# A change to a kernel

A Trainium2 kernel in raw Bass for eight cores. Each change is traced through the code before it is run; then its result is given, and at the end why.

## The inputs

From the reference program:

~~~python
D_MODEL = 1024
BATCH = 32
SEQ = 256
DEPTH = 1
DEC_BATCH = 8
DEC_SEQ = 4096
PAST_LEN = 512
GRID_W = 64
D_RNN = 1024
RNN_HEADS = 16
RNN_HEAD_DIM = D_RNN // RNN_HEADS
CONV_W = 4
CONV_LEFT = 2
LRU_C = 8.0
D_GMLP = 1024
GMLP_GROUPS = 8
GMLP_GROUP_DIM = D_GMLP // GMLP_GROUPS
CHUNK = 128
D_FF = 2816
N_MOD = 9
EPS = 1e-6
IN_COLS = 2 * D_RNN + 2 * D_GMLP + 2 * D_MODEL
IN_SPLITS = (D_RNN, 2 * D_RNN, 2 * D_RNN + D_GMLP, 2 * D_RNN + 2 * D_GMLP,
             2 * D_RNN + 2 * D_GMLP + D_MODEL)
kernel_name = "hybrid_rglru_gmlp_diffusion_step"
def setup_inputs(seed: int = 0) -> dict:
    key = jax.random.key(seed)
    ks = jax.random.split(key, 40)
    nrm = lambda k, shape, s: jax.random.normal(k, shape, jnp.float32) * s
    gain = lambda k, shape: 1.0 + 0.02 * jax.random.normal(k, shape, jnp.float32)
    L = DEPTH
    a0 = jax.random.uniform(ks[18], (L, 2, D_RNN), jnp.float32, 0.9, 0.999)
    return {
        "x_prompt": nrm(ks[0], (BATCH, SEQ, D_MODEL), 1.0),
        "x_sample": nrm(ks[1], (DEC_BATCH, DEC_SEQ, D_MODEL), 1.0),
        "state_rnn_fwd": nrm(ks[2], (DEC_BATCH, DEPTH, D_RNN), 1.0),
        "state_rnn_bwd": nrm(ks[3], (DEC_BATCH, DEPTH, D_RNN), 1.0),
        "c": nrm(ks[4], (DEC_BATCH, D_MODEL), 1.0),
        "c_ctx": nrm(ks[5], (D_MODEL,), 1.0),
        "w_mod": nrm(ks[6], (L, D_MODEL, N_MOD * D_MODEL), D_MODEL ** -0.5),
        "b_mod": nrm(ks[7], (L, N_MOD * D_MODEL), 0.02),
        "norm1": gain(ks[8], (L, D_MODEL)),
        "norm2": gain(ks[9], (L, D_MODEL)),
        "norm3": gain(ks[10], (L, D_MODEL)),
        "ff1_gate": nrm(ks[11], (L, D_MODEL, D_FF), D_MODEL ** -0.5),
        "ff1_up": nrm(ks[12], (L, D_MODEL, D_FF), D_MODEL ** -0.5),
        "ff1_down": nrm(ks[13], (L, D_FF, D_MODEL), D_FF ** -0.5),
        "w_in": nrm(ks[14], (L, D_MODEL, IN_COLS), D_MODEL ** -0.5),
        "conv_w": nrm(ks[15], (L, CONV_W, D_RNN), CONV_W ** -0.5),
        "conv_b": nrm(ks[16], (L, D_RNN), 0.02),
        "w_r": nrm(ks[17], (L, 2, RNN_HEADS, RNN_HEAD_DIM, RNN_HEAD_DIM), RNN_HEAD_DIM ** -0.5),
        "b_r": nrm(ks[19], (L, 2, D_RNN), 0.02),
        "w_i": nrm(ks[20], (L, 2, RNN_HEADS, RNN_HEAD_DIM, RNN_HEAD_DIM), RNN_HEAD_DIM ** -0.5),
        "b_i": nrm(ks[21], (L, 2, D_RNN), 0.02),
        "lam": jnp.log(a0 / (1.0 - a0)),
        "gmlp_norm": gain(ks[22], (L, D_GMLP)),
        "w_s": nrm(ks[23], (L, GMLP_GROUPS, CHUNK, CHUNK), CHUNK ** -0.5),
        "b_s": gain(ks[24], (L, GMLP_GROUPS, CHUNK)),
        "w_br": nrm(ks[25], (L, D_RNN, D_MODEL), D_RNN ** -0.5),
        "w_bg": nrm(ks[26], (L, D_GMLP, D_MODEL), D_GMLP ** -0.5),
        "w_out": nrm(ks[27], (L, D_MODEL, D_MODEL), D_MODEL ** -0.5),
        "ff2_gate": nrm(ks[28], (L, D_MODEL, D_FF), D_MODEL ** -0.5),
        "ff2_up": nrm(ks[29], (L, D_MODEL, D_FF), D_MODEL ** -0.5),
        "ff2_down": nrm(ks[30], (L, D_FF, D_MODEL), D_FF ** -0.5),
        "norm_f": gain(ks[31], (D_MODEL,)),
    }
~~~

## The kernel

This version passes the check below. Parts that the changes do not touch are left out, as marked.

~~~python
import contextlib
import math
import numpy as np
import concourse.bass as bass
import concourse.mybir as mybir
from concourse.bass_utils import run_bass_kernel_spmd
F32 = mybir.dt.float32
BF16 = mybir.dt.bfloat16
I32 = mybir.dt.int32
AF = mybir.ActivationFunctionType
ALU = mybir.AluOpType
D = 1024
DFF = 2816
NJ = DFF // 128
# ... lines 15 to 21 stand in the diff
R_CW, R_CB, R_BR, R_BI, R_LAM, R_SF, R_SB = 128, 160, 168, 184, 200, 216, 224
class Lazy:
    def __init__(self, vb, f):
        self.vb = vb
        self.f = f
    def get(self):
        return self.f(self.vb.b)
# ... lines 29 to 34 left out
def res(x):
    return x.get() if isinstance(x, Lazy) else x
class Prog:
    ENG = ("pe", "act", "dve", "pool", "sp")
# ... lines 39 to 46 left out
    def add(self, eng, emit, reads=(), writes=(), dma=False, dur=0.1, tbl=None, cost=0.0, vbs=()):
# ... lines 48 to 83 left out
        self.ops.append(dict(eng=eng, emit=emit, dma=dma, deps=deps, dur=dur, tbl=tbl, cost=cost, vbs=vbs, t=self.now, i=i,
                             grp=g, first=g is not None and self.first))
    def schedule(self, nbanks, lat, pe_lat, dma_lat, switch, bias):
# ... lines 87 to 108 left out
        def at(e, i):
# ... lines 110 to 127 left out
        while len(order) < n:
# ... lines 129 to 146 left out
            t0, e = best
# ... lines 148 to 166 left out
            dur = op["dur"]
# ... lines 168 to 183 left out
            if op["dma"]:
                st = max(end, dma_free)
# ... lines 186 to 210 left out
    def build(self, nc, stack, dma_ring):
# ... lines 212 to 227 left out
        for i, op in enumerate(ops):
# ... lines 229 to 231 left out
            for d in sorted(op["deps"], reverse=True):
# ... lines 233 to 243 left out
                waits.append(d)
# ... lines 245 to 302 left out
        def _(e):
            run("sp", e)
def build_nc():
    nc = bass.Bass("TRN2", target_bir_lowering=False)
    P = Prog()
    def din(name, shape):
        return nc.dram_tensor(name, list(shape), F32, kind="ExternalInput").ap()
    def dout(name, shape):
        return nc.dram_tensor(name, list(shape), F32, kind="ExternalOutput").ap()
    def dscr(name, shape, dt):
        return nc.dram_tensor(name, list(shape), dt, kind="Internal").ap()
# ... lines 314 to 321 left out
    stb_d = dout("stb", [128, 32])
    PIECES = {"mod": (18, 4096), "gu1": (11, 4096), "wd1": (8, 2816), "wx": (2, 4096), "wg": (2, 4096),
              "wv": (2, 4096), "wu": (2, 4096), "f1": (4, 4096), "f2": (4, 4096), "wo": (2, 4096),
              "gu2": (11, 4096), "wd2": (8, 2816)}
    WSRC = {k: din("w_" + k, [n, 128, m]) for k, (n, m) in PIECES.items()}
    WSCR = {k: dscr("s_" + k, [n, 128, m], BF16) for k, (n, m) in PIECES.items() if k != "mod"}
    XA = dscr("XA", [NT, 128, 4096], F32)
# ... lines 329 to 334 stand in the diff
    with contextlib.ExitStack() as top:
        INFO = {}
        cur = [16640]
        def al(name, shape, dt, at=None):
            n = int(np.prod(shape[1:])) * (2 if dt == BF16 else 4)
            off = cur[0] if at is None else at
            if at is None:
                cur[0] += (n + GR - 1) // GR * GR
            h = nc.alloc_sbuf_tensor_at(name, list(shape), dt, offset=off)
            INFO[h[:].name] = (off, 2 if dt == BF16 else 4)
            return h
        PS = top.enter_context(nc.psum_tensor("PS", [128, 8, 512], F32))
        psname = PS[:].name
        def keys(ap):
            if isinstance(ap, Lazy):
                return [("vb", ap.vb.i)]
            st = ap.ap
            row = st[0][0]
            lo = hi = ap.offset % row
            for step, n in st[1:]:
                d = step * (n - 1)
                if d < 0:
                    lo += d
                else:
                    hi += d
            base, sz = INFO[ap.name]
            return range((base + lo * sz) // GR, (base + hi * sz + sz - 1) // GR + 1)
        def ks(*aps):
            out = []
            for a in aps:
                if a is not None and not isinstance(a, (int, float)):
                    out.extend(keys(a))
            return out
        def vbs(*aps):
# ... lines 369 to 379 left out
        def bank(v):
            return Lazy(v, lambda b: PS[:, b, :])
        def bankc(v, lo, hi):
            return Lazy(v, lambda b: PS[:, b, lo:hi])
        def mm(out, pairs, rd, start=True, stop=True, claim=(), before=None):
            def emit(e):
# ... lines 386 to 394 left out
        def act(out, in_, func, bias=None, scale=None, accum=None, claim=()):
            def emit(e):
                kw = {}
                if bias is not None:
                    kw["bias"] = bias
                if scale is not None:
                    kw["scale"] = scale
                if accum is not None:
                    kw["accum_out"] = accum
                return e.activation(out=out, in_=res(in_), func=func, **kw)
            P.add("act", emit, ks(in_, bias, scale), ks(out, accum, *claim), dur=0.17 + 0.00085 * cols(out) + (0.1 if bias is not None else 0.0),
                  tbl=TSET[func], vbs=vbs(in_))
        def tt(eng, out, in0, in1, op):
            P.add(eng, lambda e: e.tensor_tensor(out=out, in0=res(in0), in1=res(in1), op=op), ks(in0, in1), ks(out),
                  dur=0.15 + 0.00104 * cols(out), vbs=vbs(in0, in1))
        def ts(eng, out, in0, s1, s2, op0, op1=None):
            if op1 is None:
                P.add(eng, lambda e: e.tensor_scalar(out=out, in0=res(in0), scalar1=s1, scalar2=None, op0=op0), ks(in0, s1), ks(out),
                      dur=0.15 + 0.0008 * cols(out), vbs=vbs(in0))
            else:
                P.add(eng, lambda e: e.tensor_scalar(out=out, in0=res(in0), scalar1=s1, scalar2=s2, op0=op0, op1=op1),
                      ks(in0, s1, s2), ks(out), dur=0.15 + 0.0008 * cols(out), vbs=vbs(in0))
        def stt(out, in0, scalar, in1, op0, op1):
            P.add("dve", lambda e: e.scalar_tensor_tensor(out=out, in0=res(in0), scalar=scalar, in1=res(in1), op0=op0, op1=op1),
                  ks(in0, scalar, in1), ks(out), dur=0.18 + 0.0011 * cols(out), vbs=vbs(in0, in1))
        def cp(eng, out, in_):
            P.add(eng, lambda e: e.tensor_copy(out=out, in_=res(in_)), ks(in_), ks(out), dur=0.12 + 0.0005 * cols(out), vbs=vbs(in_))
        def memset(eng, ap, val):
            P.add(eng, lambda e: e.memset(ap, val), (), ks(ap), dur=0.1 + 0.0005 * cols(ap))
        ISSUE = {"sp": 0.08, "act": 0.08, "pool": 0.9}
        def dcost(ap, scale):
            sz = 2 if ap.dtype == BF16 else 4
            n = 1
            for _, m in ap.ap:
                n *= m
# ... lines 430 to 436 stand in the diff
        XM = al("XM", [128, 8, 512], BF16)
        HM = al("HM", [128, 8, 512], BF16)
        YG = al("YG", [128, 8, 512], BF16)
        ZB = al("ZB", [128, 8, 512], BF16)
        SQ = al("SQ", [128, 8, 512], BF16)
        NW = 4
        WR = [al("WR%d" % i, [128, 4096], BF16) for i in range(NW)]
        off = lambda t: INFO[t[:].name][0]
        hoff = [cur[0], cur[0] + NJ * 1024]
        H = [al("H%d" % i, [128, NJ, 512], BF16) for i in range(2)]
        M2 = [al("M2%d" % i, [128, 8, 512], F32, at=hoff[i]) for i in range(2)]
        VN = [al("VN%d" % i, [128, 4, D], BF16, at=hoff[i]) for i in range(2)]
        UT = [al("UT%d" % i, [128, 512], F32, at=hoff[0] + 8192 + 2048 * i) for i in range(4)]
        soff = cur[0]
        cur[0] = soff + 25344
        class Pool:
            def __init__(self, tag, spec):
                self.r = {}
                for nm, (n, cols, dt, at) in spec.items():
                    sz = cols * (2 if dt == BF16 else 4)
                    self.r[nm] = [al("%s%s%d" % (tag, nm, i), [128, cols], dt, at=at + sz * i) for i in range(n)]
                self.i = {nm: 0 for nm in spec}
            def get(self, nm):
                i = self.i[nm]
                self.i[nm] = i + 1
                return self.r[nm][i % len(self.r[nm])]
        o = hoff[1]
        PF = Pool("F", {"TH": (8, 520, F32, o), "TI": (8, 520, F32, o + 16640), "BB": (3, 520, F32, o + 33280),
                        "XC": (3, 520, F32, o + 39520), "XCB": (2, 528, BF16, o + 45760), "HF": (3, 512, F32, o + 39520)})
        assert o + 47872 <= cur[0]
# ... lines 467 to 479 stand in the diff
        NTMP = 4
        TMP = [al("TMP%d" % i, [128, 512], F32) for i in range(NTMP)]
        BD = al("BD", [128, 2, 2, 8, 128], BF16)
        GVB = al("GVB", [128, D], F32)
        WST = al("WST", [128, 8, 128], BF16)
        BSH = al("BSH", [2, 8, 128], BF16)
# ... lines 486 to 494 left out
        ONES = al("ONES", [128, 128], BF16)
# ... lines 496 to 510 left out
        def temp():
            t = TMP[tcnt[0] % NTMP]
            tcnt[0] += 1
            return t
# ... lines 515 to 523 left out
        def piece(kind, idx, first=False):
# ... lines 525 to 543 left out
        def mod_group(i, slots=None, stage=None):
            b = nb()
            for h in range(2):
# ... lines 547 to 560 left out
                def emit(e, w=w, h=h):
# ... lines 562 to 577 left out
        def norm_sq(xg, hh):
            act(SQ[:, 4 * hh:4 * hh + 4, :], xg[:, 4 * hh:4 * hh + 4, :], AF.Square)
        def norm_mm():
            b = nb()
            mm(bank(b), [(ONES[:], SQ[:, m, :]) for m in range(8)], [SQ[:], ONES[:]])
            return b
        rcnt = [0]
        def norm_rs(b, rs):
            rcnt[0] += 1
            P.grp, P.first = ("R", rcnt[0]), True
            act(rs[:], bank(b), AF.Ln, bias=EPSC[:, 0:1], scale=1.0 / D)
            P.first = False
            act(rs[:], rs[:], AF.Exp, scale=-0.5)
            P.grp = None
        def norm_apply(t, xg, k, rs, out, m, tm=None):
            c_ = cond(t)
            tm = temp() if tm is None else tm
            stt(tm[:], xg[:, m, :], NS[:, c_, k, m:m + 1], rs[:], ALU.mult, ALU.mult)
            act(out[:, m, :], tm[:], AF.Identity, bias=sh_ap(c_, k, m))
        def pos_add(t, xg, m):
            if t >= 8:
                return
            v = xg[:, m, :].rearrange("p (a b) -> p a b", b=64)
            if m < 4:
                tv = TAB[:, m, 8 * t:8 * t + 8].unsqueeze(2).broadcast_to([128, 8, 64])
            else:
                tv = TAB[:, m - 4, :].unsqueeze(1).broadcast_to([128, 8, 64])
            tt("dve", v, v, tv, ALU.add)
        def ff_gu(which, tiles, first):
            hold = {}
            def step(j):
                if j % 2 == 0:
                    hold["w"] = piece("gu%d" % which, j // 2, first)
                w = hold["w"]
                jj = j % 2
                for (xm, h) in tiles:
                    bg = nb()
                    bu = nb()
                    wv = w[:].rearrange("p (a k n) -> p a k n", a=2, k=8)
                    sg = temp()
                    for (b, a) in ((bg, 0), (bu, 1)):
                        mm(bank(b), [(wv[:, a, kc, jj * 128:(jj + 1) * 128], xm[:, kc, :]) for kc in range(8)], [w[:], xm[:]],
                           claim=(sg[:],) if a == 0 else (), before=bg if a == 1 else None)
                    act(sg[:], bank(bg), AF.Silu)
                    tt("dve", h[:, j, :], sg[:], bank(bu), ALU.mult)
            return [(3.45 * len(tiles), lambda j=j: step(j)) for j in range(NJ)]
        def ff_d(which, tiles, first):
            def step(m):
                w = piece("wd%d" % which, m, first)
                for (t, xg, h) in tiles:
                    b = nb()
                    cut = NJ - 3 if m == 0 else NJ
                    mm(bank(b), [(w[:, j * 128:(j + 1) * 128], h[:, j, :]) for j in range(cut)],
                       [w[:, 0:2816], h[:, 0:cut, :]], stop=(cut == NJ))
                    if cut < NJ:
                        mm(bank(b), [(w[:, j * 128:(j + 1) * 128], h[:, j, :]) for j in range(cut, NJ)],
                           [w[:, 0:2816], h[:, cut:NJ, :]], start=False)
                    stt(xg[:, m, :], bank(b), GH[:, cond(t), 0 if which == 1 else 2, m:m + 1], xg[:, m, :], ALU.mult, ALU.add)
            return [(4.75 * len(tiles), lambda m=m: step(m)) for m in range(8)]
# ... lines 637 to 644 left out
        def wx_slice(pl, c, first):
            sl = pl.get("WX")
            i, q = c // 4, c % 4
            src = slice(q * 1024, (q + 1) * 1024)
            if first:
                ld("pool", sl[:], WSRC["wx"][i][:, src], cast=True)
                st("sp", WSCR["wx"][i][:, src], sl[:], [("W", "wx", i, q)])
            else:
                ld("sp", sl[:], WSCR["wx"][i][:, src], [("W", "wx", i, q)])
            return sl, 0
        def conv(pl, p, c, hm, w, o, jobs):
            b = nb()
            xc = pl.get("XC")
            xcb = pl.get("XCB")
            mm(bank(b), [(w[:, o + kc * 128:o + (kc + 1) * 128], hm[:, kc, :]) for kc in range(8)], [w[:, o:o + 1024], hm[:]],
               claim=(xc[:, 0:512],))
            W = width(p)
            tap = lambda k: vt(R_CW + 8 * k + c)
            if p < 8:
                act(xc[:, 0:512], bank(b), AF.Identity, bias=vt(R_CB + c), scale=tap(3))
                if p == 7:
                    ts("dve", xc[:, 512:513], bankc(b, 511, 512), tap(2), vt(R_CB + c), ALU.mult, ALU.add)
                for k in (2, 1, 0):
                    n0 = 3 - k
                    stt(xc[:, n0:512], bankc(b, 0, 512 - n0), tap(k), xc[:, n0:512], ALU.mult, ALU.add)
                    if p == 7 and k < 2:
                        stt(xc[:, 512:513], bankc(b, 510 + k - 1, 510 + k), tap(k), xc[:, 512:513], ALU.mult, ALU.add)
                    if p > 0:
                        stt(xc[:, 0:n0], XRC[:, c, k:3], tap(k), xc[:, 0:n0], ALU.mult, ALU.add)
                if p < 7:
                    cp("dve", XRC[:, c, 0:3], bankc(b, 509, 512))
            else:
                act(xc[:, 0:512], bank(b), AF.Identity, bias=vt(R_CB + c), scale=tap(2))
                x3 = xc[:, 0:512].rearrange("p (s l) -> p s l", l=256)
                for k, lo, hi in ((1, 1, 256), (0, 2, 256), (3, 0, 255)):
                    stt(x3[:, :, lo:hi], Lazy(b, lambda q, k=k, lo=lo, hi=hi: PS[:, q, :].rearrange("p (s l) -> p s l", l=256)[:, :, lo + k - 2:hi + k - 2]),
                        tap(k), x3[:, :, lo:hi], ALU.mult, ALU.add)
            act(xcb[:, 0:W], xc[:, 0:W], AF.Copy)
            jobs[(p, c)] = (xc, xcb)
        def gate(pl, p, c, d, xcv, jobs, s0=0, W=512):
            xc, xcb = xcv
            dc = 8 * d + c
            th = pl.get("TH")
            ti = pl.get("TI")
            spans = [(0, 512)] + ([(512, 513)] if W > 512 else [])
            for lo, hi in spans:
# ... lines 691 to 697 stand in the diff
            W = j["W"]
            stt(j["ti"][:, 0:W], j["ti"][:, 0:W], 1.0, j["xc"], ALU.add, ALU.mult)
        def ex1(pl, j, g):
            W, dc = j["W"], j["dc"]
            A = j["th"][:, 0:W]
            j["bb"] = pl.get("BB")
            P.grp, P.first = g, True
            act(A, A, AF.Exp, bias=L4[:, dc:dc + 1], scale=L4[:, dc:dc + 1], claim=(j["bb"][:, 0:W],))
            P.grp, P.first = None, False
            j["g"] = g
            stt(j["bb"][:, 0:W], A, 0.99999994, A, ALU.min, ALU.mult)
        def ex2(j):
            B = j["bb"][:, 0:j["W"]]
            P.grp = j["g"]
            act(B, B, AF.Ln, bias=ONEC[:, 0:1], scale=-1.0)
            P.grp = None
        def ex3(j):
            B = j["bb"][:, 0:j["W"]]
            P.grp = j["g"]
            act(B, B, AF.Exp, bias=LNH[:, 0:1], scale=0.5)
            P.grp = None
        def bx(j):
            W = j["W"]
            tt("dve", j["bb"][:, 0:W], j["bb"][:, 0:W], j["ti"][:, 0:W], ALU.mult)
        def scan(out, a, b, init):
            P.add("dve", lambda e: e.tensor_tensor_scan(out=out, data0=a, data1=b, initial=init, op0=ALU.mult, op1=ALU.add),
                  ks(a, b, init), ks(out), dur=0.2 + 0.0021 * cols(out))
        def scan_f(p, c, j):
            bb, A, W, h = j["bb"], j["th"], j["W"], j["ti"]
            if p < 8:
                s0 = 1 if p == 0 else 0
                init = vt(R_SF + c) if p == 0 else CAR[:, 0, c:c + 1]
                scan(h[:, s0:W], A[:, s0:W], bb[:, s0:W], init)
                if p < 7:
                    cp("dve", CAR[:, 0, c:c + 1], h[:, W - 1:W])
            else:
                for s_ in range(2):
                    q = slice(256 * s_, 256 * s_ + 256)
                    scan(h[:, q], A[:, q], bb[:, q], 0.0)
                cp("dve", STF[:, 2 * (p - 8):2 * (p - 8) + 2, c], h[:, 0:512].rearrange("p (s l) -> p s l", l=256)[:, :, 255])
        def scan_b(p, c, j):
            bb, A, h = j["bb"], j["th"], j["ti"]
            if p < 8:
                init = vt(R_SB + c) if p == 7 else CAR[:, 1, c:c + 1]
                scan(h[:, 0:512][:, ::-1], A[:, 0:512][:, ::-1], bb[:, 0:512][:, ::-1], init)
                if p > 0:
                    cp("dve", CAR[:, 1, c:c + 1], h[:, 0:1])
            else:
                for s_ in range(2):
                    q = slice(256 * s_, 256 * s_ + 256)
                    scan(h[:, q][:, ::-1], A[:, q][:, ::-1], bb[:, q][:, ::-1], 0.0)
                cp("dve", STB[:, 2 * (p - 8):2 * (p - 8) + 2, c], h[:, 0:512].rearrange("p (s l) -> p s l", l=256)[:, :, 0])
        def yr(c, jb, hf, g):
            bb = jb["ti"][:, 0:512]
            tt("dve", bb, bb, hf, ALU.add)
            tt("dve", g[:, c, :], g[:, c, :], bb, ALU.mult)
        clock = [0.0]
        def weave(main, sides):
# ... lines 756 to 758 left out
            t0 = clock[0]
# ... lines 760 to 773 left out
        tk8 = lambda t: t[:].rearrange("p a b -> p (a b)")
        def ld_x(t, xg, r=()):
            ld("sp", tk8(xg), xin[t], r)
        def st_xa(eng, t, xg):
            st(eng, XA[t], tk8(xg), [("XA", t)])
# ... lines 779 to 782 left out
        def ld_hm(t):
            ld("sp", tk8(HM), HMS[t], [("HM", t)])
        def norm_sides(t, k, xg, rs, out, tq0, tq1, tm, ta, da, own=True):
            r = [] if tq0 is None else [(tq0, lambda: norm_sq(xg, 0))]
            r += [(tq1, lambda: norm_sq(xg, 1)), (tm, lambda: norm_rs(norm_mm(), rs))]
            for m in range(8):
                r.append((ta + da * m, lambda m=m: norm_apply(t, xg, k, rs, out, m, SQT[m % 4] if own else None)))
            return r
        def final_sides(t, xg, rs, tq0, tq1, tm, ta, da):
            def yf(m):
                stt(xg[:, m, :], xg[:, m, :], VT[:, R_NF + m:R_NF + m + 1], rs[:], ALU.mult, ALU.mult)
            r = [(tq0, lambda: norm_sq(xg, 0)), (tq1, lambda: norm_sq(xg, 1)), (tm, lambda: norm_rs(norm_mm(), rs))]
            for m in range(8):
                r.append((ta + da * m, lambda m=m: yf(m)))
            for q in range(4 if t == 0 else 1):
                n = 2 if t == 0 else 8
                r.append((ta + da * (q * n + n - 0.5), lambda q=q, n=n: st("sp" if t == 0 else "pool", yout[t][:, q * n * 512:(q + 1) * n * 512],
                                                                           xg[:, q * n:(q + 1) * n, :].rearrange("p a b -> p (a b)"), [("Y", t, q)])))
            return r
        def TC(t, i, hm, yg, gg, xg):
            return dict(t=t, vn=VN[i], m2=M2[i], hm=hm, yg=yg, gg=gg, xg=xg)
        def gr_steps(Ts, first):
            held = {}
            def step(T, c):
                if c not in held:
                    held[c] = held[c + 1] = held[c + 2] = held[c + 3] = piece("wg", c // 4, first)
                w = held[c]
                o = (c % 4) * 1024
                b = nb()
# ... lines 812 to 818 stand in the diff
                if "w" not in held:
                    held["w"] = [piece("wv", 0, first), piece("wv", 1, first)]
                hm, vn = T["hm"], T["vn"]
                gvs = []
                r = 4 * (T["t"] % 2) + n
# ... lines 824 to 830 stand in the diff
                    act(vn[:, n, h * 512:(h + 1) * 512], gv[:], AF.Square, accum=SSV[:, 2 * r + h:2 * r + h + 1])
                    gvs.append(gv)
                tt("dve", RSV[:, r:r + 1], SSV[:, 2 * r:2 * r + 1], SSV[:, 2 * r + 1:2 * r + 2], ALU.add)
                ts("dve", RSV[:, r:r + 1], RSV[:, r:r + 1], 1.0 / D, EPS, ALU.mult, ALU.add)
                tt("pool", RSV[:, r:r + 1], RSV[:, r:r + 1], NEGH[:, 0:1], ALU.pow)
                for h in range(2):
                    stt(vn[:, n, h * 512:(h + 1) * 512], gvs[h][:], RSV[:, r:r + 1], GVB[:, h * 512:(h + 1) * 512], ALU.mult, ALU.mult)
            return [(3.5, lambda T=T, n=n: step(T, n)) for n in range(4) for T in Ts]
        def u_steps(Ts, first):
            held = {}
            gu = {}
            lag = 3 if len(Ts) == 1 else 1
            def um(T, g):
                if g % 4 == 0 and (g, "w") not in held:
                    held["w"] = piece("wu", g // 4, first)
                    held[(g, "w")] = 1
                w = held["w"]
                o = (g % 4) * 1024
# ... lines 849 to 854 stand in the diff
                b = nb()
                vn = T["vn"]
                def emit(e):
                    e.matmul(PS[:, b.b, :].rearrange("p (a b) -> p a b", b=128), lhsT=ONES[0:2, :],
                             rhs=BSH[0:2, g, :].unsqueeze(1).broadcast_to([2, 4, 128]), start=True, stop=False)
                    ins = None
                    for n in range(4):
# ... lines 862 to 868 stand in the diff
                    for T in Ts:
                        um(T, g)
                if 0 <= g - lag < 8:
                    for T in Ts:
                        mix(T, g - lag)
            return [(2.4 * len(Ts), lambda g=g: step(g)) for g in range(8 + lag)]
        def f_steps(loop, Ts, first):
            held = {}
            kind = "f1" if loop == 1 else "f2"
            def step(T, f):
                if f % 2 == 0 and f not in held:
                    held[f] = held[f + 1] = piece(kind, f // 2, first)
                w = held[f]
                hm, m2 = T["hm"], T["m2"]
# ... lines 883 to 885 left out
                ta = temp()
                mm(bank(bg), [(w[:, o + kc * 128:o + (kc + 1) * 128], hm[:, kc, :]) for kc in range(8)], [w[:], hm[:]], claim=(ta[:],))
                o += 1024
                src = T["yg"] if loop == 1 else T["gg"]
                mm(bank(bo), [(w[:, o + kc * 128:o + (kc + 1) * 128], src[:, kc, :]) for kc in range(8)], [w[:], src[:]], before=bg)
                act(ta[:], bank(bg), AF.Tanh, scale=0.5)
                if loop == 1:
                    stt(m2[:, f, :], ta[:], 1.0, bank(bo), ALU.add, ALU.mult)
                else:
                    m1 = temp()
# ... lines 896 to 898 left out
        def out_steps(Ts, first):
            held = {}
            def step(T, m):
                if m % 4 == 0 and m not in held:
                    held[m] = held[m + 1] = held[m + 2] = held[m + 3] = piece("wo", m // 4, first)
                w = held[m]
                xg = T["xg"]
                o = (m % 4) * 1024
                b = nb()
                mg = T["yg"]
                mm(bank(b), [(w[:, o + kc * 128:o + (kc + 1) * 128], mg[:, kc, :]) for kc in range(8)], [w[:], mg[:]])
                stt(xg[:, m, :], bank(b), GH[:, cond(T["t"]), 1, m:m + 1], xg[:, m, :], ALU.mult, ALU.add)
# ... lines 911 to 930 left out
        for nm, at in (("0", off(BD)), ("1", off(GVB)), ("2", soff + 16384), ("3", off(HM))):
            STQ.append(al("STQ" + nm, [128, 2048], F32, at=at))
        P.now = 6.0
# ... lines 934 to 966 left out
        for m in range(8):
            norm_apply(8, XG[0], 0, RS[0], XM, m)
        P.now = 6.0
        for m in range(8):
            norm_apply(9, XG[1], 0, RS[1], YG, m, SQT[m % 4])
        def bsh():
            ld("sp", GVB[0:1, :], bs_d[:, :])
            hi = BSH[0:1, :, :].rearrange("o g p -> o (g p)")
            cp("dve", hi, GVB[0:1, :])
            lo = TMP[0]
            lob = al("BSLO", [1, D], BF16, at=INFO[lo[:].name][0])
            tt("dve", lob[:], GVB[0:1, :], hi, ALU.subtract)
            st("sp", BSHS[0:1, :], hi, ["BSHS0"])
            st("sp", BSHS[1:2, :], lob[:], ["BSHS1"])
        def consts():
            ld("sp", BSH[:].rearrange("o g p -> o (g p)"), BSHS[:, :], ["BSHS0", "BSHS1"])
            ld("sp", GVB[:], gvb_d[:, :])
            ld("pool", WST[:].rearrange("p g q -> p (g q)"), wst_d[:, :])
            for d in range(2):
                ld("pool", BD[:, d].rearrange("p a c n -> p (a c n)"), bd_d[d])
        T8 = TC(8, 0, HM, YG, ZB, XG[1])
        T9 = TC(9, 1, XM, SQ, G9, XG[0])
        sides = [(60, lambda: ld_x(0, XGT, ks(H[1][:, 7, :]))),
                 (45, lambda: mod_group(2)), (100, lambda: mod_group(3)), (140, lambda: mod_group(4))]
# ... lines 991 to 1028 stand in the diff
        def c_e1(k):
            for j in jobs(k):
                ex1(PC, j, ("C", k))
        def c_e2(k):
            for j in jobs(k):
# ... lines 1034 to 1067 stand in the diff
        ld_xa(8, XG[1])
        main = f_steps(2, Ts, True) + out_steps(Ts, True)
# ... lines 1070 to 1095 stand in the diff
                        slot = held["w"] = WR[wcnt[0] % NW]
                        wcnt[0] += 1
                        ld("sp", slot[:], WSCR["wx"][c // 4], wx_keys(c // 4))
                    conv(PF, p, c, HM, held["w"], (c % 4) * 1024, J)
                    a, n, s0 = win(p)
                    st("pool", XCS[c][:, a:a + n], J[(p, c)][0][:, s0:s0 + n], [("XC", c, p)])
                def fscan(p, c):
                    j = J[(p, c, 0)]
                    bx(j)
                    scan_f(p, c, j)
                    a, n, s0 = win(p)
                    st("pool", HFS[c][:, a:a + n], j["ti"][:, s0:s0 + n], [("HF", c, p)])
                def fe1(p, c):
                    j = J[(p, c, 0)]
                    ex1(PF, j, (p, GF(p, c), 0 if (p, c, 1) not in J else 1))
                    ex2(j)
                    ex3(j)
                for c in range(8):
                    t0 = 19 + 5.6 * c
                    sides += [(t0, lambda p=p, c=c, held=held: fconv(p, c, held)),
                              (t0 + 7.9, lambda p=p, c=c: gate(PF, p, c, 0, J[(p, c)], J)),
                              (t0 + 12.9, lambda p=p, c=c: ix(J[(p, c, 0)])),
                              (77 + 4.5 * c, lambda p=p, c=c: fe1(p, c)), (82.5 + 4.5 * c, lambda p=p, c=c: fscan(p, c))]
            if A == 3:
                sides.append((40, lambda: mod_group(8)))
            if A < 7:
# ... lines 1122 to 1129 left out
        Ts = {t: TC(t, 0, HM, YG, ZB, XG[(7 - t) % 2]) for t in range(8)}
# ... lines 1131 to 1134 left out
        sides = norm_sides(7, 1, XG[1], RS[1], HM, None, 0.1, 7, 8, 1.4)
# ... lines 1136 to 1161 left out
        for c in range(8):
            t0 = 36 + 22 * c
# ... lines 1164 to 1173 left out
        HFB = {}
        def b_ldxc(p, c):
            xc = PF.get("XC")
            xcb = PF.get("XCB")
# ... lines 1178 to 1182 left out
        def b_ldhf(p, c):
            hf = HFB[c] = PF.get("HF")
# ... lines 1185 to 1188 left out
        def b_gate(p, c):
            xc, xcb = J[(p, c)]
# ... lines 1191 to 1202 left out
        for A in range(7, -1, -1):
            xg = Ts[A]["xg"]
            main = ff_gu(2, [(XM, H[0])], False) + ff_d(2, [(A, xg, H[0])], False)
            sides = final_sides(A, xg, RS[0], 100, 114, 118, 121, 2.4)
            if A >= 1:
                B = A - 1
                T = Ts[B]
                main += f_steps(1, [T], False) + f_steps(2, [T], False) + out_steps([T], False)
                for c in range(8):
                    t0 = 6 + 8.3 * c
# ... lines 1213 to 1226 left out
def make_in_maps(inputs):
# ... lines 1228 to 1244 left out
    def gu(wg, wu):
# ... lines 1246 to 1269 left out
    for kind, nm in enumerate(("w_r", "w_i")):
# ... lines 1271 to 1317 left out
~~~

## The check

Each version is built for the chip and then run in the instruction-level simulator with its race detector on. The run must end, and the outputs must be finite and agree with the reference within bounds. A version can fail by a data race, a semaphore race, a deadlock, NaN or inf, wrong values, a read of memory that it has not written, or a refusal by the build. The simulator fills memory that was never written with NaN and refuses most reads of bytes that still belong to an earlier tile.

## Change 1, to the kernel above

~~~diff
--- before.py
+++ after.py
@@ -15,7 +15,7 @@
 NT = 10
 EPS = 1e-6
 GR = 32
-DMABW = 270000.0
+DMABW = 320000.0
 SWITCH_BIAS = 6.0
 PE_LAT = 0.15
 R_C0, R_C1, R_BMOD, R_N1, R_N2, R_N3, R_NF = 0, 8, 16, 88, 96, 104, 112
@@ -329,6 +329,8 @@
     HMS = dscr("HMS", [NT, 128, 4096], BF16)
     XCS = dscr("XCS", [8, 128, 5120], F32)
     HFS = dscr("HFS", [8, 128, 5120], F32)
+    XC2 = dscr("XC2", [2, 8, 128, 512], F32)
+    HF2 = dscr("HF2", [2, 8, 128, 512], F32)
     XB = dscr("XB", [2, 128, 4096], F32)
     XM3 = dscr("XM3", [3, 128, 4096], BF16)
     BSHS = dscr("BSHS", [2, D], BF16)
@@ -430,7 +432,7 @@
             return n * sz * scale / DMABW
         def ld(eng, out, in_, r=(), cast=False):
             P.add(eng, lambda e: e.dma_start(out=out, in_=in_), list(r), ks(out), dma=True, dur=ISSUE[eng],
-                  cost=dcost(out, 2.6 if cast else 1.0))
+                  cost=dcost(out, 2.0 if cast else 1.0))
         def st(eng, out, in_, w=()):
             P.add(eng, lambda e: e.dma_start(out=out, in_=in_), ks(in_), list(w), dma=True, dur=ISSUE[eng], cost=dcost(in_, 1.0))
         XG = [al("XG%d" % i, [128, 8, 512], F32) for i in range(2)]
@@ -467,13 +469,13 @@
         sq = off(SQ)
         PD = Pool("D", {"TH": (4, 520, F32, soff), "TI": (4, 520, F32, soff + 8320), "BB": (3, 520, F32, soff + 16640),
                         "XC": (2, 520, F32, sq), "XCB": (2, 528, BF16, sq + 4160), "WX": (1, 1024, BF16, soff + 22912)})
-        x0, x1 = off(XG[0]), off(XG[1])
+        x0 = off(XG[0])
+        P0 = Pool("Z", {"TH": (6, 520, F32, o), "TI": (6, 520, F32, o + 12480), "BB": (3, 520, F32, o + 24960),
+                        "XC": (3, 520, F32, o + 31200), "XCB": (2, 528, BF16, o + 37440), "WX": (4, 1024, BF16, o + 39552)})
+        assert o + 47744 <= cur[0]
         PC = Pool("C", {"TH": (4, 520, F32, soff), "TI": (4, 520, F32, soff + 8320), "BB": (4, 520, F32, soff + 16640),
-                        "XC": (3, 520, F32, x0 + 8192), "XCB": (1, 528, BF16, x0 + 14432), "WX": (3, 1024, BF16, hoff[1] + 16384)})
-        PC.r["XC"].append(al("CXC3", [128, 520], F32, at=hoff[0] + 16384))
-        PC.r["WX"].append(al("CWX3", [128, 1024], BF16, at=hoff[0] + 18464))
-        PC.r["XCB"].append(al("CXCB1", [128, 528], BF16, at=hoff[0] + 20512))
-        PC.r["XCB"] += [al("CXCB%d" % (2 + i), [128, 528], BF16, at=x1 + 1056 * i) for i in range(2)]
+                        "XC": (3, 512, F32, hoff[0] + 16384), "HF": (8, 512, F32, off(XG[1])), "XCB": (4, 512, BF16, x0 + 8192)})
+        PC.r["XC"] += [al("CXC%d" % (3 + i), [128, 512], F32, at=(hoff[1] + 16384, x0 + 12288)[i // 3] + 2048 * (i % 3)) for i in range(5)]
         G9 = al("G9", [128, 8, 512], BF16, at=x0)
         XGT = al("XGT", [128, 8, 512], F32, at=soff)
         RS = [al("RS%d" % i, [128, 512], F32) for i in range(2)]
@@ -691,7 +693,7 @@
                 for kind, dst, hb in ((0, th, HBR), (1, ti, HBI)):
                     b = nb()
                     mm(bankc(b, 0, hi - lo), [(BD[:, d, kind, c, :], xcb[:, s0 + lo:s0 + hi])],
-                       [BD[:, d, kind, c, :], xcb[:, s0 + lo:s0 + hi]])
+                       [BD[:, d, kind, c, :], xcb[:, s0 + lo:s0 + hi]], claim=(dst[:, lo:hi],))
                     act(dst[:, lo:hi], bankc(b, 0, hi - lo), AF.Tanh, bias=hb[:, dc:dc + 1], scale=0.5)
             jobs[(p, c, d)] = dict(th=th, ti=ti, W=W, xc=xc[:, s0:s0 + W], dc=dc)
         def ix(j):
@@ -812,7 +814,8 @@
                 hm = T["hm"]
                 mm(bank(b), [(w[:, o + kc * 128:o + (kc + 1) * 128], hm[:, kc, :]) for kc in range(8)], [w[:], hm[:]])
                 act(T["gg"][:, c, :], bank(b), AF.Gelu_apprx_tanh)
-            return [(1.75, lambda T=T, c=c: step(T, c)) for T in Ts for c in range(8)]
+            return [(1.75, lambda T=T, c=c: step(T, c)) for c in range(8) for T in Ts]
+        vcnt = [-1]
         def v_steps(Ts, first):
             held = {}
             def step(T, n):
@@ -824,7 +827,8 @@
                 for h in range(2):
                     w = held["w"][h]
                     b = nb()
-                    gv = temp()
+                    vcnt[0] += 1
+                    gv = temp() if vcnt[0] % 4 < 2 else UT[vcnt[0] // 4 % 2 * 2 + vcnt[0] % 2]
                     mm(bank(b), [(hm[:, kc, n * 128:(n + 1) * 128], w[:, kc * 512:(kc + 1) * 512]) for kc in range(8)],
                        [hm[:], w[:]], claim=(gv[:],))
                     act(gv[:], bank(b), AF.Gelu_apprx_tanh)
@@ -849,6 +853,7 @@
                 b = nb()
                 hm = T["hm"]
                 t = gu[(T["t"], g)] = UT[(g * len(Ts) + Ts.index(T)) % 4]
+                gu[(T["t"], g, "b")] = b
                 mm(bank(b), [(w[:, o + kc * 128:o + (kc + 1) * 128], hm[:, kc, :]) for kc in range(8)], [w[:], hm[:]], claim=(t[:],))
                 act(t[:], bank(b), AF.Gelu_apprx_tanh)
             def mix(T, g):
@@ -862,7 +867,7 @@
                         ins = e.matmul(PS[:, b.b, n * 128:(n + 1) * 128], lhsT=vn[:, n, g * 128:(g + 1) * 128],
                                        rhs=WST[:, g, :], start=False, stop=(n == 3))
                     return ins
-                P.add("pe", emit, ks(ONES[:], BSH[:], WST[:], vn[:]), ks(bank(b)), dur=0.5, vbs=(b,))
+                P.add("pe", emit, ks(ONES[:], BSH[:], WST[:], vn[:]) + [("vo", gu[(T["t"], g, "b")].i)], ks(bank(b)), dur=0.5, vbs=(b,))
                 tt("dve", T["yg"][:, g, :], gu[(T["t"], g)][:], bank(b), ALU.mult)
             def step(g):
                 if g < 8:
@@ -991,38 +996,86 @@
         for m in range(8):
             sides.append((90 + 2 * m, lambda m=m: pos_add(0, XGT, m)))
         sides += norm_sides(0, 0, XGT, RS[0], ZB, 108, 112, 118, 122, 3)
-        sides.append((150, lambda: st("sp", XM3[2], tk8(ZB), [("XM3", 2)])))
         sides += [(205, lambda: norm_sq(XG[0], 0))]
         weave(ff_gu(1, [(XM, H[0]), (YG, H[1])], True) + ff_d(1, [(8, XG[0], H[0]), (9, XG[1], H[1])], True), sides)
         STQ.clear()
         bsh()
         consts()
-        norm_sq(XG[0], 1)
-        norm_rs(norm_mm(), RS[0])
+        J = {}
+        WXH = {}
+        TT = (8, 9)
+        HMX = {8: HM, 9: XM}
+        def n2(t, xg, hm):
+            rs = RS[t - 8]
+            if t == 9:
+                norm_sq(xg, 0)
+            norm_sq(xg, 1)
+            norm_rs(norm_mm(), rs)
+            for m in range(8):
+                norm_apply(t, xg, 1, rs, hm, m)
+            st_xa("sp", t, xg)
+        def z_front(c):
+            WXH[c] = wx_slice(P0, c, True)
+            for t in TT:
+                w, o = WXH[c]
+                conv(P0, t, c, HMX[t], w, o, J)
+                st("pool", XC2[t - 8, c], J[(t, c)][0][:, 0:512], [("XC2", t, c)])
+        def z_gates(c):
+            for t in TT:
+                gate(P0, t, c, 0, J[(t, c)], J)
+        def z_ix(c):
+            for t in TT:
+                ix(J[(t, c, 0)])
+        def z_e(c):
+            js = [J[(t, c, 0)] for t in TT]
+            for j in js:
+                ex1(P0, j, ("Z", c))
+            for j in js:
+                ex2(j)
+            for j in js:
+                ex3(j)
+        def z_scan(c):
+            for t in TT:
+                j = J[(t, c, 0)]
+                bx(j)
+                scan_f(t, c, j)
+                st("pool", HF2[t - 8, c], j["ti"][:, 0:512], [("HF2", t, c)])
+        def n1_sides(t, xg, tl, out=XM):
+            r = [(tl, lambda: ld_x(t, xg))]
+            for m in range(8):
+                r.append((50 + 1.4 * m, lambda m=m: pos_add(t, xg, m)))
+            r += norm_sides(t, 0, xg, RS[0], out, 62, 66, 70, 77, 2.2)
+            return r
+        sides = [(0.2, lambda: n2(8, XG[0], HM)), (6, lambda: n2(9, XG[1], XM)), (26, lambda: ld_x(0, XG[1]))]
         for m in range(8):
-            norm_apply(8, XG[0], 1, RS[0], HM, m)
-        st_xa("sp", 8, XG[0])
-        J = {}
-        def GF(p, c):
-            return c // 2
-        WXH = {}
-        def c_front(k):
-            T = (T8, T9)[k % 2]
-            for c in (2 * (k // 2), 2 * (k // 2) + 1):
-                if k % 2 == 0:
-                    WXH[c] = wx_slice(PC, c, True)
-                w, o = WXH[c]
-                conv(PC, T["t"], c, T["hm"], w, o, J)
+            sides.append((44 + 2 * m, lambda m=m: pos_add(0, XG[1], m)))
+        for c in range(8):
+            t0 = 17 + 11 * c
+            sides += [(t0, lambda c=c: z_front(c)), (t0 + 6, lambda c=c: z_gates(c)), (t0 + 10.5, lambda c=c: z_ix(c)),
+                      (t0 + 15, lambda c=c: z_e(c)), (t0 + 19, lambda c=c: z_scan(c))]
+        sides += n1_sides(1, XG[0], 24, YG)
+        sides += [(96, lambda: st("sp", XM3[2], tk8(YG), [("XM3", 2)]))]
+        sides += [(45, lambda: mod_group(5)), (85, lambda: mod_group(6))]
+        sides.append((101, lambda: norm_sq(XG[1], 0)))
+        weave(ff_gu(1, [(ZB, H[0])], False) + ff_d(1, [(0, XG[1], H[0])], False), sides)
         def kk(k):
             return 8 + k % 2, (2 * (k // 2), 2 * (k // 2) + 1)
+        def c_front(k):
+            t, cs = kk(k)
+            for c in cs:
+                xc = PC.get("XC")
+                xcb = PC.get("XCB")
+                ld("pool", xc[:], XC2[t - 8, c], [("XC2", t, c)])
+                J[(t, c)] = (xc, xcb)
         def c_gates(k):
             t, cs = kk(k)
-            for d in range(2):
-                for c in cs:
-                    gate(PC, t, c, d, J[(t, c)], J)
+            for c in cs:
+                xc, xcb = J[(t, c)]
+                act(xcb[:], xc[:], AF.Copy)
+                gate(PC, t, c, 1, J[(t, c)], J)
         def jobs(k):
             t, cs = kk(k)
-            return [J[(t, c, d)] for d in range(2) for c in cs]
+            return [J[(t, c, 1)] for c in cs]
         def c_ix(k):
             for j in jobs(k):
                 ix(j)
@@ -1034,34 +1087,28 @@
                 ex2(j)
             for j in jobs(k):
                 ex3(j)
+        CHF = {}
+        def c_hf(k):
+            t, cs = kk(k)
+            for c in cs:
+                hf = CHF[(t, c)] = PC.get("HF")
+                ld("pool", hf[:], HF2[t - 8, c], [("HF2", t, c)])
         def c_scan(k):
             t, cs = kk(k)
             for j in jobs(k):
                 bx(j)
             for c in cs:
-                scan_f(t, c, J[(t, c, 0)])
+                scan_b(t, c, J[(t, c, 1)])
             for c in cs:
-                scan_b(t, c, J[(t, c, 1)])
-        def c_yr(k):
-            t, cs = kk(k)
-            for c in cs:
-                yr(c, J[(t, c, 1)], J[(t, c, 0)]["ti"][:, 0:512], (T8, T9)[k % 2]["gg"])
-        def n9():
-            norm_sq(XG[1], 0)
-            norm_sq(XG[1], 1)
-            norm_rs(norm_mm(), RS[1])
-            for m in range(8):
-                norm_apply(9, XG[1], 1, RS[1], XM, m)
-            st_xa("sp", 9, XG[1])
-        sides = [(2, n9), (1, lambda: c_front(0)), (9, lambda: c_gates(0)), (13, lambda: c_ix(0))]
-        for c in range(8):
-            t0 = 17 + 22 * c
-            sides += [(t0, lambda c=c: c_e1(c)), (t0 + 3.5, lambda c=c: c_e2(c)), (t0 + 9, lambda c=c: c_scan(c)),
-                      (t0 + 12, lambda c=c: c_yr(c))]
-            if c < 7:
-                sides += [(t0 + 3, lambda c=c: c_front(c + 1)), (t0 + 13, lambda c=c: c_gates(c + 1)),
-                          (t0 + 18, lambda c=c: c_ix(c + 1))]
-        sides += [(100, lambda: mod_group(5)), (150, lambda: mod_group(6)), (180, lambda: mod_group(7))]
+                yr(c, J[(t, c, 1)], CHF[(t, c)][:], (T8, T9)[k % 2]["gg"])
+        sides = [(0.5, lambda: st_xa("pool", 0, XG[1]))]
+        sides += norm_sides(0, 1, XG[1], RS[0], YG, None, 0.1, 5, 6, 1.4, False)
+        sides += [(18, lambda: st("pool", HMS[0], tk8(YG), [("HM", 0)]))]
+        for k in range(8):
+            t0 = 4 + 17 * k
+            sides += [(t0 - 36, lambda k=k: c_front(k)), (t0, lambda k=k: c_gates(k)), (t0 + 4, lambda k=k: c_ix(k)),
+                      (t0 + 6, lambda k=k: c_e1(k)), (t0 + 9, lambda k=k: c_e2(k)), (max(t0 - 20, 17.2), lambda k=k: c_hf(k)), (t0 + 14, lambda k=k: c_scan(k))]
+        sides += [(40, lambda: mod_group(7))]
         Ts = [T8, T9]
         main = gr_steps(Ts, True) + v_steps(Ts, True) + u_steps(Ts, True) + f_steps(1, Ts, True)
         weave(main, sides)
@@ -1070,26 +1117,23 @@
         sides = [(56.5, lambda: ld_xa(9, XG[0])), (56.6, lambda: ld("sp", tk8(XM), XM3[2], [("XM3", 2)]))]
         sides += [(72, lambda: st("pool", XB[0], tk8(XG[1]), [("XB", 0)]))]
         weave(main, sides)
-        def n1_sides(t, xg, tl):
-            r = [(tl, lambda: ld_x(t, xg))]
-            for m in range(8):
-                r.append((50 + 1.4 * m, lambda m=m: pos_add(t, xg, m)))
-            r += norm_sides(t, 0, xg, RS[0], XM, 62, 66, 70, 77, 2.2)
-            return r
-        for A in range(8):
+        def GF(p, c):
+            return c // 2
+        for A in range(1, 8):
             xg = XG[A % 2]
             xo = XG[1 - A % 2]
             p = A - 1
             main = ff_gu(1, [(XM, H[0])], False) + ff_d(1, [(A, xg, H[0])], False)
-            if A == 0:
-                sides = norm_sides(8, 2, XG[1], RS[0], HM, 0.1, 0.2, 4, 6, 1.2, False) + norm_sides(9, 2, XG[0], RS[1], ZB, 4.1, 4.2, 8, 16, 1.2)
-                sides += [(17, lambda: st("pool", XM3[0], tk8(HM), [("XM3", 0)])), (26, lambda: st("pool", XM3[1], tk8(ZB), [("XM3", 1)])), (0.1, lambda: st("pool", XB[1], tk8(XG[0]), [("XB", 1)])),
-                          (28, lambda: ld_x(0, XG[0]))]
+            if A == 1:
+                sides = norm_sides(8, 2, XG[1], RS[0], YG, 0.1, 0.2, 4, 6, 1.2, False) + norm_sides(9, 2, XG[0], RS[1], ZB, 4.1, 4.2, 8, 16, 1.2)
+                sides += [(17, lambda: st("pool", XM3[0], tk8(YG), [("XM3", 0)])), (26, lambda: st("pool", XM3[1], tk8(ZB), [("XM3", 1)])), (0.1, lambda: st("pool", XB[1], tk8(XG[0]), [("XB", 1)])),
+                          (0.05, lambda: ld_hm(0)), (28, lambda: ld_x(1, XG[1]))]
                 for m in range(8):
-                    sides.append((40 + 1.2 * m, lambda m=m: pos_add(0, XG[0], m)))
+                    sides.append((40 + 1.2 * m, lambda m=m: pos_add(1, XG[1], m)))
             else:
                 sides = norm_sides(p, 1, xo, RS[1], HM, None, 0.1, 5, 6, 1.4)
                 sides += [(0.2, lambda p=p, xo=xo: st_xa("pool", p, xo)), (18, lambda p=p: st_hm(p, HM))]
+            if A >= 1:
                 held = {}
                 def fconv(p, c, held):
                     if c % 4 == 0:
~~~

### Trace

1. Hunks in order.
 - `DMABW` and the cast factor alter modelled DMA cost only.
 - `XC2`, `HF2`: new DRAM scratch, [2, 8, 128, 512] F32.
 - Pools: new `P0` at `o`; `PC` is re-laid over H[0], H[1], XG[0] and XG[1]; `x1` goes.
 - `gate`: a `claim` on TH/TI.
 - `gr_steps`: loop order. `v_steps`: half the `gv` tiles become `UT`.
 - `u_steps`: an extra `("vo", ...)` read.
 - New z weave: forward recurrence of tiles 8 and 9 beside ff1 of tile 0.
 - C weave: backward recurrence only, reading `XC2`/`HF2`; tile 0's second norm moves here.
 - The A loop starts at 1.

2. Sizes. `hoff[1] = o`, `soff = o + 22528`, and `cur[0] = o + 47872` at that point. P0: TH 6·2080 = 12480, TI to 24960, BB to 31200, XC to 37440, XCB 2·1056 to 39552, WX 4·2048 to 47744. Each offset matches the code, and the assert holds. PC: XC0–2 end at hoff[0]+22528, exactly H[0]'s end; XC3–5 end at hoff[1]+22528; XC6–7 end at x0+16384, and XCB fills x0+8192 to x0+12288. G9 ends at x0+8192. HF is 8·2048 = 16384, all of XG[1]. No overlap inside PC, and names such as `CXC3` do not collide with `CXCB0`. Nothing grows.

3. Dependencies are recorded in program order by byte keys, so the question is whether program order ever overwrites a live tile. In the z weave the main list uses H[0] only, so P0 over H[1] and soff is free; XGT was consumed into ZB in the first weave, and ZB is the ff1 input.

4. z rotation. `z_front(c)` at 17+11c takes 2 of 3 XC and both XCB. `z_gates(c)` at 23+11c reads XCB, `z_ix(c)` at 27.5+11c reads XC, and `z_front(c+1)` comes at 28+11c. The margin is 0.5, but the order is right provided sides run by time, as the unsorted lists of the passing kernel require. TH/TI: 6 slots, 2 per trip; trip c+3's gates are at 56+11c, after `z_scan(c)` at 36+11c. BB: trip c+1's `z_e` at 43+11c is also after that scan. Last trip: scan at 113, main length 22·3.45+8·4.75 = 113.9.

5. Is XG[1] reused too soon in the z weave? `n2(9)` at 6 reads and stores it, then `ld_x(0, XG[1])` at 26, pos_add 44–58, ff_d from 75.9. XG[0]: `n2(8)` at 0.2, then tile 1 at 24, normed into YG by 92.4 and stored to `XM3[2]` at 96. `norm_sq(XG[1], 0)` at 101 needs m = 0..3, finished by 94.9. SQ is not written between 101 and the next weave by any printed line. RS[0] goes to tile 8 first, then at 70 to tile 1, then to tile 0 in the next weave.

6. C weave rotation. `c_front(k)` at 17k−32, gates at 17k+4, ix at 17k+8. XC has 8 slots at two per k, so front k+4 at 17k+36 follows ix(k). XCB is written in `c_gates`, in order. HF: `c_hf(k)` at max(17k−16, 17.2). Tile 0's last `norm_apply` reads XG[1] at 6+9.8 = 15.8, and its XA store is at 0.5, so the first HF load at 17.2 comes after both. HF slots of k return at 17k+52, after the scan at 17k+18. `scan_b` writes ti and `yr` adds the HF tile: the old sum, with the forward half through DRAM under keys `("HF2", t, c)` and `("XC2", t, c)`, written in the z weave.

7. Does `yr` multiply gg before gelu writes it? First `yr` is at 18 for T8, c = 0, 1; with the c-major order those gelus are at 0 and 3.5. T9's first `yr` is at 35, and gr ends at 28. Piece reuse: `held[c..c+3]` is still set at c = 0 and 4. Closed.

8. YG as tile 0's norm output is stored to `HMS[0]` at 18; u_steps writes T8's yg only after gr and v, 56. T9's yg is SQ, free after the norm at 5. Mod groups: 5 before out_steps, 6 and 7 before norm 3, 8 still at A == 3.

9. `v_steps`: vcnt 0,1 take temps; 2,3 take UT0, UT1; 4,5 take temps; 6,7 take UT2, UT3. UT sits at hoff[0]+8192..16384, past VN[0] and below PC's XC. u_steps uses UT only later. `gu[..., "b"]` is set in `um` before `mix` reads it, and the extra key only adds an order. `act` on these SBUF tiles and DMAs between SBUF and DRAM are legal; no DMA or pool operation touches PSUM.

10. Can the new `claim` or `vo` read close a wait cycle? Each points to earlier operations in program order, so the graph stays acyclic. The claim also stops a gate matmul from taking a bank while its destination is busy. The scheduler's bank rules are left out, so nothing is concluded from them.

11. A = 1. XM comes from `XM3[2]`, now tile 1 as written at 96. Tile 8's norm goes to YG (dead after out_steps), tile 9's to ZB. HM is loaded from `HMS[0]` at 0.05; the first fconv is at 19. `ld_x(1, XG[1])` at 28 follows tile 8's norm, last at 14.4, and XB[0]'s earlier store. XB[1] is stored at 0.1.

12. One roles swap remains: `xo` is now XG[0], read by tile 9's `norm_apply` until 16+8.4 = 24.4, where formerly `xo` was XG[1], free at 14.4. The next tile's load into `xo` is in the left-out lines after `if A < 7:`. A load time below 24.4 would overwrite tile 9's last block; the printed lines do not show it, so it stays an open risk and not a finding.

13. Weighing: no printed line yields an overwrite, a missing writer or an illegal operand. The riskiest visible access is HF loading into XG[1], closed by `max(t0 - 20, 17.2)`. The open point is the unseen load time of step 12, which would give wrong values. The forecast is a pass.

Verdict before the run: it passes the check (chance of passing: 66 in 100).

### Result

The version passed the check. It also gave the right result on a Trainium2 chip.

## Why change 1 passed

A near version read memory that it had not written, or went out of bounds:

~~~text
RuntimeError: Attempt to read data for sbuf tensor XG1_44 (id: 7) accessed memory that's potentially conflicting with
  - CHF0_146 (line 345, 
~~~

From that version to this one:

~~~diff
--- before.py
+++ after.py
@@ -1052,5 +1052,5 @@
         for c in range(8):
             t0 = 17 + 11 * c
-            sides += [(t0, lambda c=c: z_front(c)), (t0 + 8, lambda c=c: z_gates(c)), (t0 + 13, lambda c=c: z_ix(c)),
+            sides += [(t0, lambda c=c: z_front(c)), (t0 + 6, lambda c=c: z_gates(c)), (t0 + 10.5, lambda c=c: z_ix(c)),
                       (t0 + 15, lambda c=c: z_e(c)), (t0 + 19, lambda c=c: z_scan(c))]
         sides += n1_sides(1, XG[0], 24, YG)
@@ -1108,5 +1108,5 @@
             t0 = 4 + 17 * k
             sides += [(t0 - 36, lambda k=k: c_front(k)), (t0, lambda k=k: c_gates(k)), (t0 + 4, lambda k=k: c_ix(k)),
-                      (t0 + 6, lambda k=k: c_e1(k)), (t0 + 9, lambda k=k: c_e2(k)), (t0 - 20, lambda k=k: c_hf(k)), (t0 + 14, lambda k=k: c_scan(k))]
+                      (t0 + 6, lambda k=k: c_e1(k)), (t0 + 9, lambda k=k: c_e2(k)), (max(t0 - 20, 17.2), lambda k=k: c_hf(k)), (t0 + 14, lambda k=k: c_scan(k))]
         sides += [(40, lambda: mod_group(7))]
         Ts = [T8, T9]
~~~

The fragile place is the C weave. There `PC`'s eight `HF` tiles lie on `off(XG[1])`, while tile 0's residual in XG[1] still has to be normed and stored. `norm_apply` for tile 0 runs at 6 + 1.4m, so its last block is at 15.8, and `st_xa("pool", 0, XG[1])` is at 0.5.

`max(t0 - 20, 17.2)` puts the first two `c_hf` calls at 17.2 and the third at 18, after both. The rule comes from the code and the message: two tiles may share bytes only if the old tile's last reader is recorded before the new tile's first write, unless the old tile is written again in full before its later readers.

The near version has `t0 - 20`, so `c_hf(0)` falls at -16 and `c_hf(1)` at 1. Slots 0 and 1 (CHF0, CHF1) are blocks 0 and 1 of XG[1]. They are loaded before the norm reads them, and the message names a read of `XG1_44` against `CHF0_146`. Which reader of XG1 is first is not printed; likely the store or a `norm_apply`.

The other hunk guards a second rotation. With `t0 + 13`, `z_ix(c)` at 30 + 11c would follow `z_front(c+1)` at 28 + 11c, which reuses one of three XC slots; at `t0 + 10.5` it precedes it. That fault alone was not run.

The trace in hindsight. The forecast was right. Step 6 decided it: `c_hf(k)` at max(17k−16, 17.2) against 15.8 for the last `norm_apply` and 0.5 for the store. The near run's message confirms that this order matters. Step 4 closed the other rotation with its margin of 0.5, which is 28 − 27.5. Step 4 assumed that `weave` runs its sides by time, which stands in left-out lines, and step 10 left the scheduler's bank rules open. Step 12 left the load time after `if A < 7:` open; the simulator and chip results agree with it being late enough, though those lines are not printed.

To carry over. When a change lays rotating load tiles over a buffer that an earlier phase still holds, compute the trace time of the first loads, negative offsets included, against the last read and store of that buffer. Do the same for each slot taken again by the next trip.
